# Encoder block: gated FFN, bidirectional mLSTM with convolution mixer, gated FFN

A Trainium2 kernel in Tile, and a series of changes to it. Each change is traced through the code, then its result is given.

The kernel runs a gated feed-forward layer, a mixer that joins a gated convolution with a bidirectional mLSTM in four chunks of 128 tokens, and a second feed-forward layer, over 512 tokens of width 1024. Most weights stream through `rawp` by DMA and are split into high and low F32R parts in `wpool` (12 slots), so that each product with a weight block is three matmuls. In `ffn` the first two column blocks are computed plainly in two token halves; from `PLAIN` on, `w_pair` and `combine_x` prepare a seven-product scheme. All PSUM work shares the tag `ps`, whose 8 slots are the 8 banks. Tile derives slots, semaphores and order from the reads and writes of each tile.

## The inputs

The reference program's inputs, by name, type and shape:

~~~text
x: float32 [1, 512, 1024]
norm_ffn1_pre: float32 [1, 1024]
norm_ffn1_post: float32 [1, 1024]
w_ffn1_in: float32 [1, 1024, 5632]
w_ffn1_out: float32 [1, 2816, 1024]
norm_mix_pre: float32 [1, 1024]
norm_mix_post: float32 [1, 1024]
w_mix_in: float32 [1, 1024, 3088]
conv_w: float32 [1, 3, 512]
conv_b: float32 [1, 512]
gate_i_bias: float32 [1, 8]
gate_f_bias: float32 [1, 8]
mlstm_norm: float32 [1, 512]
w_mix_out: float32 [1, 1024, 1024]
norm_ffn2_pre: float32 [1, 1024]
norm_ffn2_post: float32 [1, 1024]
w_ffn2_in: float32 [1, 1024, 5632]
w_ffn2_out: float32 [1, 2816, 1024]
~~~

## The kernel

This version passes the check below.

~~~python
from contextlib import ExitStack
import concourse.bass as bass
import concourse.tile as tile
from concourse import mybir
from concourse.masks import make_identity
from concourse._compat import with_exitstack
F32 = mybir.dt.float32
F32R = mybir.dt.float32r
BF16 = mybir.dt.bfloat16
AF = mybir.ActivationFunctionType
ALU = mybir.AluOpType
AX = mybir.AxisListType
PSUM = bass.MemoryType.PSUM
P = 128
D = 1024
S = 512
NT = S // P
KD = D // P
DFF = 2816
NF = DFF // P
NH = 4
DK = 64
DV = 128
EPS = 1e-6
NEG = -1e30
TAIL = 5
WARM = 24
WARM2 = 4
ON_POOL = (0, 1)
PLAIN = 2
@with_exitstack
def encoder_kernel(ctx: ExitStack, tc: tile.TileContext, a: dict, out: bass.AP):
    nc = tc.nc
    const = ctx.enter_context(tc.tile_pool(name="const", bufs=1))
    xpool = ctx.enter_context(tc.tile_pool(name="xpool", bufs=NT))
    big = ctx.enter_context(tc.tile_pool(name="big", bufs=13))
    wpool = ctx.enter_context(tc.tile_pool(name="wpool", bufs=12))
    rawp = ctx.enter_context(tc.tile_pool(name="rawp", bufs=4))
    gbp = ctx.enter_context(tc.tile_pool(name="gbp", bufs=2))
    t4p = ctx.enter_context(tc.tile_pool(name="t4p", bufs=2))
    t2p = ctx.enter_context(tc.tile_pool(name="t2p", bufs=6))
    small = ctx.enter_context(tc.tile_pool(name="small", bufs=4))
    psum = ctx.enter_context(tc.tile_pool(name="psum", bufs=8, space=PSUM))
    uid = [0]
    def nm(s):
        uid[0] += 1
        return f"{s}_{uid[0]}"
    def bigt(dt=F32):
        return big.tile([P, 4, 516], dt, tag="big", name=nm("big"))
    def ps():
        return psum.tile([P, 512], F32, tag="ps", name=nm("ps"))
    def t2(dt=F32):
        return t2p.tile([P, 512], dt, tag="t2", name=nm("t2"))
    def t4(dt=F32):
        return t4p.tile([P, 1024], dt, tag="t4", name=nm("t4"))
    def sm(shape, dt=F32, tag="sm"):
        return small.tile(shape, dt, tag=tag, name=nm(tag))
    def f32(ap):
        return ap.bitcast(F32)
    def blk(i, n=P):
        return slice(i * n, (i + 1) * n)
    def ch(v):
        return v.rearrange("p (c t) -> p c t", t=P)
    w1i, w1o = a["w_ffn1_in"][0], a["w_ffn1_out"][0]
    wm, wo = a["w_mix_in"][0], a["w_mix_out"][0]
    w2i, w2o = a["w_ffn2_in"][0], a["w_ffn2_out"][0]
    BG, CG, HC, Q0, K0, V0, O0, GT = 0, 512, 1024, 1536, 1792, 2048, 2560, 3072
    MIXK = (0, 1, 2, 4, 5, 6, 7, 3)
    def cols(w, c0):
        return w[:, c0:c0 + P].rearrange("(k p) f -> p k f", p=P), KD
    def rows(w, r0):
        return w[r0:r0 + P, :], 1
    def one(v):
        return [v[0]], v[1]
    stream = []
    for w_in, w_out in ((w1i, w1o), (w2i, w2o)):
        if w_in is w2i:
            stream += [cols(wm, c) for c in (Q0, Q0 + P, K0, K0 + P)]
            stream += [cols(wm, O0 + i * P) for i in range(4)]
            stream += [cols(wm, CG)]
            stream += [(wm[blk(i, 2 * P), V0:V0 + 512].rearrange("(k p) f -> p k f", p=P), 2) for i in range(4)]
            for i in range(4):
                stream += [cols(wm, c + i * P) for c in ((CG, HC, BG) if i else (HC, BG))]
            stream += [rows(wo, k * P) for k in MIXK[:5]]
        for j in range(NF):
            pair = [cols(w_in, j * P), cols(w_in, DFF + j * P)]
            stream += pair if j < PLAIN else [([v[0] for v in pair], KD)]
        stream += [rows(w_out, k * P) for k in range(NF)]
    stream = [v if isinstance(v[0], list) else one(v) for v in stream]
    loaded, ready = [], []
    pos, done = [0], [0]
    def w_load(n):
        for _ in range(n):
            if pos[0] < len(stream):
                aps, kk = stream[pos[0]]
                pos[0] += 1
                raws = []
                for ap in aps:
                    raw = rawp.tile([P, 1024], F32, tag="raw", name=nm("raw"))
                    nc.sync.dma_start(raw if kk == 1 else raw.rearrange("p (k f) -> p k f", k=kk), ap)
                    raws.append(raw)
                loaded.append((raws, kk))
    def w_pair(g, u):
        def wt(n):
            return wpool.tile([P, 1024], F32R, tag="w", name=nm(n))
        def add(o, a_, b_, op):
            nc.vector.tensor_tensor(out=o, in0=a_, in1=b_, op=op)
        c = (slice(0, 512), slice(512, 1024))
        s1 = t2()
        add(s1, u[:, c[0]], u[:, c[1]], ALU.add)
        add(u[:, c[0]], g[:, c[0]], u[:, c[0]], ALU.subtract)
        gh, gl = wt("whi"), wt("wlo")
        split(gh, gl, g)
        add(g[:, c[0]], s1, g[:, c[0]], ALU.subtract)
        add(g[:, c[1]], g[:, c[1]], g[:, c[0]], ALU.subtract)
        s1w = wt("ws1")
        split(s1w[:, c[0]], s1w[:, c[1]], s1)
        ch_, cl = wt("whi"), wt("wlo")
        split(ch_, cl, g)
        uh, ul = wt("whi"), wt("wlo")
        split(uh, ul, u)
        def q(h_, l_, a_, b_):
            return tuple(v[:, r].rearrange("p (k f) -> p k f", k=KD // 2) for v, r in ((h_, a_), (l_, b_)))
        return {
            1: q(gh, gl, c[0], c[0]), 2: q(gh, gl, c[1], c[1]), 5: q(s1w, s1w, c[0], c[1]),
            6: q(ch_, cl, c[0], c[0]), 3: q(ch_, cl, c[1], c[1]),
            7: q(uh, ul, c[0], c[0]), 4: q(uh, ul, c[1], c[1]),
        }
    def w_split(n):
        for _ in range(n):
            if not loaded:
                w_load(1)
            if not loaded:
                return
            raws, kk = loaded.pop(0)
            if len(raws) == 2:
                ready.append(w_pair(*raws))
                continue
            raw = raws[0]
            hi = wpool.tile([P, 1024], F32R, tag="w", name=nm("whi"))
            lo = wpool.tile([P, 1024], F32R, tag="w", name=nm("wlo"))
            eng = nc.gpsimd if done[0] in ON_POOL else nc.vector
            done[0] += 1
            split(hi, lo, raw, eng)
            if kk > 1:
                hi, lo = (v.rearrange("p (k f) -> p k f", k=kk) for v in (hi, lo))
            ready.append((hi, lo))
    def w_get(ahead=2):
        w_split(max(0, 1 + ahead - len(ready)))
        return ready.pop(0)
    x_t = [xpool.tile([P, D], F32, tag="x", name=f"x{tb}") for tb in range(NT)]
    def x_load(tb, parts=1):
        for i in range(parts):
            h = blk(i, D // parts)
            nc.sync.dma_start(x_t[tb][:, h], a["x"][0, blk(tb), h])
    def gain(name, parts=1):
        g = gbp.tile([P, D], F32, tag="gb", name=nm("gb"))
        for i in range(parts):
            h = blk(i, D // parts)
            nc.sync.dma_start(g[:, h], a[name][:, h].broadcast_to([P, D // parts]))
        return g
    x_load(0, 2)
    x_load(1, 2)
    g_pre = gain("norm_ffn1_pre", 2)
    w_load(2)
    x_load(2)
    x_load(3)
    w_load(2)
    ident = const.tile([P, P], F32, name="ident")
    make_identity(nc, ident)
    nhalf = const.tile([P, 4], F32, name="nhalf")
    nc.gpsimd.memset(nhalf, -0.5)
    warm = const.tile([P, 256], BF16, name="warm")
    nc.gpsimd.memset(warm, 0.0)
    pw = ps()
    for _ in range(WARM):
        nc.tensor.matmul(pw[:, 0:256], warm[:, 0:P], warm, start=True, stop=True)
    def split(hi, lo, src, eng=nc.vector):
        nc.scalar.copy(out=hi, in_=src)
        eng.tensor_tensor(out=lo, in0=src, in1=f32(hi), op=ALU.subtract)
    def rstd(parts, n, mul, tag="rs"):
        w = parts[0].shape[1]
        acc = None
        for p_ in parts:
            t = sm([P, 4], tag=tag)
            if acc is None:
                nc.vector.tensor_scalar(out=t[:, 0:w], in0=p_, scalar1=mul / n, scalar2=mul * EPS, op0=ALU.mult, op1=ALU.add)
            else:
                nc.vector.scalar_tensor_tensor(out=t[:, 0:w], in0=p_, scalar=mul / n, in1=acc, op0=ALU.mult, op1=ALU.add)
            acc = t[:, 0:w]
        r = sm([P, 4], tag=tag)
        nc.gpsimd.tensor_tensor(out=r[:, 0:w], in0=acc, in1=nhalf[:, 0:w], op=ALU.pow)
        return r[:, 0:w]
    junk = const.tile([P, 512], BF16, name="junk")
    def sumsq(src):
        s = sm([P, 1], tag="ss")
        nc.scalar.activation(junk[:, 0:src.shape[1]], src, AF.Square, accum_out=s)
        return s
    def new_xT():
        return [bigt(F32R) for _ in range(2)], [bigt(F32R) for _ in range(2)]
    def new_xq():
        return {"q": {}, "f": {}}
    def xq_tile(xq, key):
        if key not in xq["q"]:
            xq["q"][key] = bigt(F32R)
        return xq["q"][key]
    def xq_hl(xq, key):
        t = xq_tile(xq, key)
        return t[:, :, 0:256], t[:, :, 256:512]
    def flip_q(tb, xs, xq, halves=(0, 1)):
        for b in halves:
            pt = ps()
            for k in range(4):
                nc.tensor.transpose(out=pt[:, blk(k)], in_=xs[:, blk(4 * b + k)], identity=ident)
            hi, lo = xq_hl(xq, (b, tb // 2))
            split(hi[:, :, blk(tb % 2)], lo[:, :, blk(tb % 2)], ch(pt))
            if b not in xq["f"]:
                xq["f"][b] = bigt()
            nc.scalar.copy(xq["f"][b][:, :, blk(tb)], ch(pt))
    def combine_x(xq):
        f = xq["f"]
        h0, h1 = slice(0, 256), slice(256, 512)
        b11, b12, b21, b22 = f[0][:, :, h0], f[0][:, :, h1], f[1][:, :, h0], f[1][:, :, h1]
        def sub(o, a_, b_):
            nc.vector.tensor_tensor(out=o, in0=a_, in1=b_, op=ALU.subtract)
        def put(key, v):
            hi, lo = xq_hl(xq, key)
            split(hi, lo, v)
        v1, v3 = (t4().rearrange("p (k t) -> p k t", k=4) for _ in range(2))
        sub(v1, b12, b11)
        put("t1", v1)
        sub(v3, b22, b12)
        sub(b22, b22, v1)
        put("t2", b22)
        put("t3", v3)
        sub(b21, b21, b22)
        put("t4", b21)
    def pre_norm(tb, g):
        xs = t4()
        r = rstd([sumsq(x_t[tb][:, blk(i, 512)]) for i in range(2)], D, 1.0)
        for i in range(2):
            h = blk(i, 512)
            nc.vector.scalar_tensor_tensor(out=xs[:, h], in0=x_t[tb][:, h], scalar=r, in1=g[:, h], op0=ALU.mult, op1=ALU.mult)
        return xs
    def flip(tb, xs, xT, halves=(0, 1)):
        for b in halves:
            pt = ps()
            for k in range(4):
                nc.tensor.transpose(out=pt[:, blk(k)], in_=xs[:, blk(4 * b + k)], identity=ident)
            split(xT[0][b][:, :, blk(tb)], xT[1][b][:, :, blk(tb)], ch(pt))
    def post_norm(tb, acc, g, mul, after=None):
        t = [t2() for _ in range(2)]
        def weigh(i):
            nc.vector.tensor_tensor(out=t[i], in0=acc[i], in1=g[:, blk(i, 512)], op=ALU.mult)
        s0 = sumsq(acc[0])
        weigh(0)
        r = rstd([s0, sumsq(acc[1])], D, mul)
        weigh(1)
        for i in range(2):
            h = blk(i, 512)
            nc.vector.scalar_tensor_tensor(out=x_t[tb][:, h], in0=t[i], scalar=r, in1=x_t[tb][:, h], op0=ALU.mult, op1=ALU.add)
            if after:
                after(tb, h)
    def xk(xT, hl, k, sl):
        return xT[hl][k // 4][:, k % 4, sl]
    FULL = slice(0, 512)
    def mm_cols(o, w, xT, sl=FULL, hooks=None, i=None):
        hi, lo = w
        n = 0
        for ww, xx in ((hi, 0), (hi, 1), (lo, 0)):
            if hooks and (i, n // KD) in hooks:
                hooks[i, n // KD]()
            for k in range(KD):
                nc.tensor.matmul(o, ww[:, k, :], xk(xT, xx, k, sl), start=n == 0, stop=n == 3 * KD - 1)
                n += 1
    def mm_part(o, w, x, first):
        hi, lo = w
        n = 0
        for ww, xx in ((hi, 0), (hi, 1), (lo, 0)):
            for k in range(4):
                nc.tensor.matmul(o, ww[:, k, :], x[xx][:, k, :], start=first and n == 0, stop=n == 11, skip_group_check=True)
                n += 1
    def ffn(xq, between, finish, mid=None, within=None):
        h = [bigt() for _ in range((NF + 3) // 4)]
        def act(j, pg, pu):
            sg = t2()
            nc.scalar.activation(sg, pg, AF.Silu)
            nc.vector.tensor_tensor(out=h[j // 4][:, j % 4, 0:512], in0=pu, in1=sg, op=ALU.mult)
        def plain(o, w, th, hooks=None, i=None):
            hi, lo = w
            n = 0
            for ww, xx in ((hi, 0), (hi, 1), (lo, 0)):
                if hooks and (i, n // KD) in hooks:
                    hooks[i, n // KD]()
                for k in range(KD):
                    nc.tensor.matmul(
                        o, ww[:, k, :], xq_hl(xq, (k // 4, th))[xx][:, k % 4, :], start=n == 0, stop=n == 3 * KD - 1)
                    n += 1
        ws, pts = [], []
        for i in range(2 * PLAIN):
            ws.append(w_get(min(2, 3 - i) if i < 3 else 1))
            pts.append(ps())
            plain(pts[i][:, 0:256], ws[i], 0, between, i)
        for i in range(2 * PLAIN):
            plain(pts[i][:, 256:512], ws[i], 1)
            if i == 0:
                combine_x(xq)
            if i % 2:
                act(i // 2, pts[i - 1], pts[i])
        h0, h1 = slice(0, 256), slice(256, 512)
        right = {1: (0, 0), 2: (1, 0), 3: (1, 1), 4: "t4", 5: "t1", 6: "t2", 7: "t3"}
        def product(n, w, o, first):
            mm_part(o[:, h0], w[n], xq_hl(xq, right[n]), first)
        def last(j, w, x, c, u):
            product(4, w, x, False)
            hj = h[j // 4][:, j % 4, :]
            nc.vector.tensor_tensor(out=hj[:, h0], in0=x[:, h0], in1=c[:, h0], op=ALU.mult)
        pending = None
        for j in range(PLAIN, NF):
            w = w_get(1 if j < NF - 1 else 2)
            x, y, z = ps(), ps(), ps()
            a_, u, c = t2(), t2(), t2()
            product(1, w, x, True)
            nc.scalar.copy(a_[:, h0], x[:, h0])
            product(5, w, y, True)
            nc.scalar.copy(u[:, h0], y[:, h0])
            if pending:
                last(*pending)
            product(6, w, x, False)
            nc.scalar.copy(a_[:, h1], x[:, h0])
            product(3, w, y, False)
            nc.vector.tensor_tensor(out=c[:, h1], in0=y[:, h0], in1=a_[:, h1], op=ALU.add)
            product(2, w, z, True)
            nc.vector.tensor_tensor(out=c[:, h0], in0=z[:, h0], in1=a_[:, h0], op=ALU.add)
            nc.scalar.activation(c, c, AF.Silu)
            product(7, w, x, False)
            nc.vector.tensor_tensor(out=u[:, h1], in0=x[:, h0], in1=u[:, h0], op=ALU.add)
            nc.vector.tensor_tensor(out=h[j // 4][:, j % 4, h1], in0=u[:, h1], in1=c[:, h1], op=ALU.mult)
            pending = (j, w, x, c, u)
        last(*pending)
        acc = [[ps(), ps()] for _ in range(NT)]
        hs = None
        ks = {}
        def mm_out(tb, half, k, hT, w):
            for hh, ww in ((0, 0), (0, 1), (1, 0)):
                nc.tensor.matmul(
                    acc[tb][half], hT[hh][:, blk(tb)], w[ww][:, blk(half, 512)],
                    start=(k == 0 and hh == 0 and ww == 0), stop=(k == NF - 1 and hh == 1),
                )
        for k in range(NF):
            if k % 2 == 0:
                hs = bigt(F32R)
            hT = (hs[:, 2 * (k % 2), 0:512], hs[:, 2 * (k % 2) + 1, 0:512])
            split(hT[0], hT[1], h[k // 4][:, k % 4, 0:512])
            ks[k] = (hT, w_get(2 if k < NF - TAIL else min(2, NF - 1 - k)))
            if k == 12 and mid:
                mid()
            if k < NF - TAIL:
                for tb in range(NT):
                    for half in range(2):
                        mm_out(tb, half, k, *ks[k])
        for tb in range(NT):
            todo = [(half, k) for half in range(2) for k in range(NF - TAIL, NF)]
            if tb == NT - 1 and mid:
                todo.sort(key=lambda v: v[1])
            for n, (half, k) in enumerate(todo):
                if n == 4 and within:
                    within(tb)
                mm_out(tb, half, k, *ks[k])
            finish(tb, acc[tb])
    xT1 = new_xq()
    xs = [pre_norm(tb, g_pre) for tb in range(2)]
    for b in range(2):
        for tb in range(2):
            flip_q(tb, xs[tb], xT1, (b,))
            if tb == b == 0:
                for i in range(WARM2):
                    nc.tensor.transpose(out=pw[:, 0:P], in_=xs[0][:, blk(i % 4)], identity=ident)
    st1 = {}
    def rest1(tb):
        st1[tb] = pre_norm(tb, g_pre)
    def rows8(rows, base):
        v = ident[0:rows, base:base + 64].rearrange("p (d x) -> p d x", d=2)
        return v[:, :, 0:4]
    selc = const.tile([P, 8], F32, name="selc")
    nc.vector.tensor_tensor(
        out=selc.rearrange("p (d h) -> p d h", d=2), in0=rows8(P, 0), in1=rows8(P, 64), op=ALU.add,
    )
    selp = const.tile([P, 8, DK], F32R, name="selp")
    nc.vector.tensor_copy(selp, selc.broadcast_to([P, 8, DK]))
    pm = const.tile([36, 4], F32, name="pm")
    nc.vector.tensor_reduce(
        out=pm, in_=selc[0:36].rearrange("p (q e) -> p q e", e=2), axis=AX.X, op=ALU.add,
    )
    par = const.tile([36, 2], F32, name="par")
    nc.vector.tensor_reduce(
        out=par, in_=selc[0:36].rearrange("p (q e) -> p e q", e=2), axis=AX.X, op=ALU.add,
    )
    parl = const.tile([36, 2, DK], F32, name="parl")
    nc.vector.tensor_copy(parl, par.broadcast_to([36, 2, DK]))
    vrows = const.tile([20, P], F32, name="vrows")
    nc.sync.dma_start(vrows[0:12], a["conv_w"][0].rearrange("k (c p) -> (k c) p", p=P))
    nc.sync.dma_start(vrows[12:16], a["conv_b"][0].rearrange("(c p) -> c p", p=P))
    nc.sync.dma_start(vrows[16:20], a["mlstm_norm"][0].rearrange("(c p) -> c p", p=P))
    gbias = const.tile([P, 1], F32, name="gbias")
    nc.gpsimd.memset(gbias, 0.0)
    for i, (nme, d) in enumerate((("gate_i_bias", 0), ("gate_i_bias", 1), ("gate_f_bias", 0), ("gate_f_bias", 1))):
        nc.sync.dma_start(
            gbias[32 * i:32 * i + 4, :], a[nme][0, 4 * d:4 * d + 4].rearrange("(p o) -> p o", o=1)
        )
    wg = {}
    def wgates():
        raw = small.tile([P, KD, 16], F32, tag="rawg", name="rawg", bufs=1)
        nc.sync.dma_start(raw, wm[:, GT:GT + 16].rearrange("(k p) f -> p k f", p=P))
        gt = bigt(F32R).rearrange("p q f -> p (q f)")
        nc.gpsimd.memset(f32(gt[:, 0:2048]), 0.0)
        hi, lo = (gt[:, blk(i, 1024)].rearrange("p (k f) -> p k f", k=KD) for i in range(2))
        rv = raw.rearrange("p k (q h) -> p k q h", h=4)
        hv = hi.rearrange("p k (q h) -> p k q h", h=32)
        lv = lo.rearrange("p k (q h) -> p k q h", h=32)
        for q in range(4):
            nc.gpsimd.tensor_copy(out=hv[:, :, q, 0:4], in_=rv[:, :, q, :])
            nc.gpsimd.tensor_tensor(out=lv[:, :, q, 0:4], in0=rv[:, :, q, :], in1=f32(hv[:, :, q, 0:4]), op=ALU.subtract)
        wg[0] = (hi, lo)
    g_post1 = gain("norm_ffn1_post")
    st = {}
    def finish1(tb, acc):
        if tb == 0:
            st["g"] = gain("norm_mix_pre")
            st["xT"] = new_xT()
            st["acc"] = {}
        st["acc"][tb] = acc
        for b in {0: (0,), 1: (1,), 2: (), 3: (2, 3)}[tb]:
            post_norm(b, st["acc"][b], g_post1, 4.0)
            st[b] = pre_norm(b, st["g"])
    def within1(tb):
        if tb >= 2:
            flip(tb - 2, st[tb - 2], st["xT"])
    ffn(xT1, {(1, 0): lambda: rest1(2), (1, 1): lambda: rest1(3), (2, 0): lambda: flip_q(2, st1[2], xT1), (2, 2): lambda: flip_q(3, st1[3], xT1)}, finish1, wgates, within1)
    xT = st["xT"]
    pg, pq0, pq1, pk0, pk1 = pts = [ps() for _ in range(5)]
    jobs = [wg[0]] + [w_get(min(2, 3 - i)) for i in range(4)]
    hooks = {(2, 0): lambda: flip(2, st[2], xT), (4, 2): lambda: flip(3, st[3], xT)}
    for half in range(2):
        for i, (pt, w) in enumerate(zip(pts, jobs)):
            mm_cols(pt[:, blk(half, 256)], w, xT, blk(half, 256), hooks if half == 0 else None, i)
    qk = bigt()
    nc.scalar.mul(qk[:, 0, 0:512], pq0, DK ** -0.5)
    nc.scalar.mul(qk[:, 1, 0:512], pq1, DK ** -0.5)
    nc.scalar.copy(qk[:, 2, 0:512], pk0)
    nc.scalar.copy(qk[:, 3, 0:512], pk1)
    RA, RB = bigt(), bigt()
    nc.gpsimd.memset(RA[0:36, 0:2], 0.0)
    I, F = RA[0:36, 0, 0:512], RA[0:36, 1, 0:512]
    T1, T2 = RA[0:36, 2, 0:512], RA[0:36, 3, 0:512]
    B, A = RB[0:36, 0, 0:512], RB[0:36, 1, 0:512]
    CM, U = RB[0:36, 2, 0:512], RB[0:36, 3, 0:512]
    nc.gpsimd.memset(U, 1.0)
    nc.gpsimd.memset(ch(U)[:, :, 0:1], 0.0)
    HLT = bigt(F32R)
    UHL, IHL = HLT[:, 0, 0:512], HLT[:, 1, 0:512]
    nc.gpsimd.memset(f32(HLT[:, 0:2]), 0.0)
    sel = HLT.rearrange("p q f -> p (q f)")[:, 1032:1032 + 8 * P].rearrange("p (j m) -> p j m", m=P)
    QT = bigt()
    Q1, Q2 = QT[:, 0, 0:512], QT[0:36, 1, 0:512]
    nc.gpsimd.memset(QT[:, 0:2], 0.0)
    gm = const.tile([36, 4, 8], F32, name="gm")
    amax, gsum, mprev, aco = gm[:, 0, 0:4], gm[:, 1, 0:4], gm[:, 2, :], gm[:, 3, 0:4]
    nc.vector.memset(mprev[:, 0:1], NEG)
    sigT = bigt()
    vaug = bigt()
    vv = vaug.rearrange("p c (h e) -> p c h e", e=DV + 1)
    nc.gpsimd.memset(vv[:, :, :, DV:DV + 1], 1.0)
    def rev(v):
        return v[:, ::-1]
    def dirs(fn):
        for d in range(2):
            fn(32 * d, (lambda v: v) if d == 0 else rev)
    def chain1():
        for dst, q in ((F, 2), (I, 0)):
            for d in range(2):
                src = pg[32 * (q + d):32 * (q + d) + 4, :]
                nc.vector.tensor_scalar(
                    out=dst[32 * d:32 * d + 4, :], in0=src if d == 0 else rev(src),
                    scalar1=gbias[32 * (q + d):32 * (q + d) + 4, :], scalar2=None, op0=ALU.add,
                )
        nc.vector.scalar_tensor_tensor(out=T1, in0=F, scalar=-1.0, in1=F, op0=ALU.mult, op1=ALU.min)
        nc.scalar.activation(T1, T1, AF.Exp)
        nc.vector.tensor_scalar(out=T2, in0=T1, scalar1=1.0, scalar2=None, op0=ALU.add)
        nc.scalar.activation(CM, T2, AF.Ln)
        nc.vector.scalar_tensor_tensor(out=T2, in0=T2, scalar=-1.0, in1=T1, op0=ALU.add, op1=ALU.subtract)
        nc.vector.scalar_tensor_tensor(out=F, in0=F, scalar=0.0, in1=CM, op0=ALU.min, op1=ALU.subtract)
        nc.vector.tensor_tensor(out=F, in0=F, in1=T2, op=ALU.add)
        nc.gpsimd.memset(T1, 0.0)
        nc.gpsimd.memset(ch(T1)[:, :, 0:1], NEG)
    def chain2():
        nc.vector.tensor_tensor_scan(out=B, data0=U, data1=F, initial=0.0, op0=ALU.mult, op1=ALU.add)
        nc.vector.tensor_tensor(out=A, in0=I, in1=B, op=ALU.subtract)
        nc.vector.tensor_tensor_scan(out=CM, data0=T1, data1=A, initial=0.0, op0=ALU.add, op1=ALU.max)
        nc.vector.tensor_copy(out=amax, in_=ch(CM)[:, :, P - 1])
        nc.vector.tensor_copy(out=gsum, in_=ch(B)[:, :, P - 1])
        nc.vector.tensor_tensor_scan(out=mprev[:, 1:5], data0=amax, data1=gsum, initial=NEG, op0=ALU.max, op1=ALU.add)
        nc.vector.tensor_tensor(out=ch(U), in0=ch(CM), in1=m4, op=ALU.max)
        nc.vector.tensor_tensor(out=gsum, in0=gsum, in1=mprev[:, 1:5], op=ALU.subtract)
        nc.vector.tensor_tensor(out=aco, in0=gsum, in1=mprev[:, 0:4], op=ALU.add)
        nc.scalar.activation(aco, aco, AF.Exp)
    m4 = mprev[:, 0:4].broadcast_to([36, 4, P])
    def chain3():
        nc.vector.tensor_tensor(out=T2, in0=B, in1=U, op=ALU.add)
        nc.vector.tensor_tensor(out=ch(T1), in0=m4, in1=ch(U), op=ALU.subtract)
        nc.scalar.activation(T1, T1, AF.Exp)
        nc.vector.tensor_tensor(out=ch(CM), in0=ch(A), in1=gsum.broadcast_to([36, 4, P]), op=ALU.add)
        def f_u(p0, r):
            s_ = slice(p0, p0 + 4)
            l_ = slice(64 + p0, 64 + p0 + 4)
            nc.scalar.activation(r(Q1[l_]), T2[s_], AF.Exp, scale=-1.0)
            nc.scalar.activation(r(Q2[s_]), CM[s_], AF.Exp)
            nc.vector.tensor_scalar(out=r(UHL[s_]), in0=U[s_], scalar1=-1.0, scalar2=None, op0=ALU.mult)
            nc.vector.scalar_tensor_tensor(
                out=r(UHL[l_]), in0=U[s_], scalar=-1.0, in1=f32(r(UHL[s_])), op0=ALU.mult, op1=ALU.subtract)
            nc.scalar.copy(out=r(Q1[s_]), in_=A[s_])
        dirs(f_u)
    def chain4():
        def f_e(p0, r):
            s_ = slice(p0, p0 + 4)
            l_ = slice(64 + p0, 64 + p0 + 4)
            nc.scalar.copy(out=r(IHL[s_]), in_=T1[s_])
            nc.vector.tensor_tensor(out=r(IHL[l_]), in0=T1[s_], in1=f32(r(IHL[s_])), op=ALU.subtract)
        dirs(f_e)
        nc.vector.tensor_tensor(
            out=acd, in0=aco.rearrange("p (o c) -> p o c", o=1).broadcast_to([36, 4, 4]),
            in1=pm.broadcast_to([36, 4, 4]), op=ALU.mult,
        )
        nc.vector.tensor_copy(sel, selc.broadcast_to([P, 8, P]))
    acd = const.tile([36, 4, 4], F32, name="acd")
    def gate_o(i, src):
        e = t2()
        nc.scalar.activation(e, src, AF.Exp, scale=-1.0)
        nc.vector.tensor_scalar(out=e, in0=e, scalar1=1.0, scalar2=None, op0=ALU.add)
        nc.vector.reciprocal(out=e, in_=e)
        nc.vector.tensor_scalar(out=sigT[:, i, 0:512], in0=e, scalar1=vec[:, 16 + i:17 + i], scalar2=None, op0=ALU.mult)
    def col(hooks=None):
        pt = ps()
        mm_cols(pt, w_get(), xT, FULL, hooks, 0)
        return pt
    pv = ps()
    nc.tensor.transpose(out=pv[:, 0:20], in_=vrows, identity=ident[0:20, 0:20])
    vec = const.tile([P, 20], F32, name="vec")
    nc.vector.tensor_copy(vec, pv[:, 0:20])
    chain1()
    po = [col()]
    chain2()
    po.append(col())
    gate_o(0, po[0])
    chain3()
    po.append(col())
    gate_o(1, po[1])
    chain4()
    pkn = [ps(), ps()]
    for c in range(NT):
        for pr in range(2):
            nc.tensor.transpose(
                out=pkn[c // 2][:, blk(2 * (c % 2) + pr)], in_=qk[:, 2 + pr, blk(c)], identity=ident,
            )
    cs = {}
    def conv(n, hooks=None):
        i, j = n // 3, n % 3
        pt = col(hooks)
        if j == 0:
            cs[0] = t2()
            nc.scalar.copy(cs[0], pt)
        elif j == 1:
            cg = cs[0]
            nc.vector.tensor_tensor(out=cg, in0=pt, in1=cg, op=ALU.mult)
            acc = cs[1] = t2()
            nc.vector.tensor_scalar(
                out=acc, in0=cg, scalar1=vec[:, 4 + i:5 + i], scalar2=vec[:, 12 + i:13 + i], op0=ALU.mult, op1=ALU.add)
            nc.vector.scalar_tensor_tensor(
                out=acc[:, 1:512], in0=cg[:, 0:511], scalar=vec[:, i:i + 1], in1=acc[:, 1:512], op0=ALU.mult, op1=ALU.add)
            nc.vector.scalar_tensor_tensor(
                out=acc[:, 0:511], in0=cg[:, 1:512], scalar=vec[:, 8 + i:9 + i], in1=acc[:, 0:511], op0=ALU.mult, op1=ALU.add)
        else:
            acc = cs[1]
            nc.vector.tensor_tensor(out=acc, in0=pt, in1=acc, op=ALU.mult)
            split(yc[0][:, i, 0:512], yc[1][:, i, 0:512], acc)
    po.append(col())
    gate_o(2, po[2])
    conv(0)
    pn1, pn2 = ps(), ps()
    pn2v = pn2[:, 0:256].rearrange("p (c r) -> p c r", r=64)
    for c in range(NT):
        nc.tensor.transpose(out=pn1[:, blk(c)], in_=Q1[:, blk(c)], identity=ident)
    for c in range(NT):
        nc.tensor.transpose(out=pn2v[:, c, 0:36], in_=Q2[:, blk(c)], identity=ident[0:36, 0:36])
    nc.tensor.matmul(
        pn2[:, 256:272], parl.rearrange("p e x -> p (e x)"), acd.rearrange("p q c -> p (q c)"),
        start=True, stop=True,
    )
    Ct = bigt()
    Cf = Ct.rearrange("p q f -> p (q f)")
    Cs = Cf[:, 0:12 * 129].rearrange("p (q i e) -> p q i e", q=4, i=3)
    nat1 = Cf[:, 1552:2064].rearrange("p (c r) -> p c r", r=P)
    nc.scalar.copy(nat1, ch(pn1))
    nat2 = const.tile([P, NT, 36], F32, name="nat2")
    nc.scalar.copy(nat2, pn2v[:, :, 0:36])
    acb = const.tile([P, 4, 4], F32, name="acb")
    nc.scalar.copy(acb.rearrange("p q c -> p (q c)"), pn2[:, 256:272])
    gate_o(3, po[3])
    kpt = bigt()
    kp = kpt.rearrange("p q f -> p (q f)")[:, 0:6 * 256].rearrange("p (d i h e) -> p d i h e", d=2, i=3, h=NH)
    def weigh_k():
        for c in range(NT):
            for d in range(2):
                i = c if d == 0 else 3 - c
                if i < 3:
                    nc.vector.tensor_tensor(
                        out=kp[:, d, i],
                        in0=pkn[c // 2][:, blk(c % 2, 256)].rearrange("p (h e) -> p h e", e=DK),
                        in1=nat2[:, c, 32 * d:32 * d + 4].broadcast_to([P, NH, DK]), op=ALU.mult,
                    )
    qt_pair = {}
    def weigh_q():
        for pr in range(2):
            qt = gbp.tile([P, D], F32, tag="gb", name=nm("qt"))
            for d in range(2):
                pi = ps()
                nc.tensor.matmul(
                    pi, selp[:, 4 * d + 2 * pr:4 * d + 2 * pr + 2, :].rearrange("p a b -> p (a b)"), IHL,
                    start=True, stop=True,
                )
                nc.vector.tensor_tensor(out=qt[:, blk(d, 512)], in0=pi, in1=qk[:, pr, 0:512], op=ALU.mult)
            qt_pair[pr] = qt
    wv = [w_get(min(2, 3 - i)) for i in range(4)]
    for tb in range(NT):
        pv_ = ps()
        n = 0
        for k in range(KD):
            hi, lo = wv[k // 2]
            for xx, ww in ((0, hi), (0, lo), (1, hi)):
                nc.tensor.matmul(pv_, xk(xT, xx, k, blk(tb)), ww[:, k % 2, :], start=n == 0, stop=n == 3 * KD - 1)
                n += 1
        nc.scalar.copy(vv[:, tb, :, 0:DV], pv_.rearrange("p (h e) -> p h e", e=DV))
        if tb == 0:
            weigh_k()
            weigh_q()
    ym = (bigt(F32R), bigt(F32R))
    yc = (bigt(F32R), bigt(F32R))
    hs = {}
    def states():
        for d in range(2):
            for pr in range(2):
                pc = ps()
                for i in range(3):
                    c = i if d == 0 else 3 - i
                    for e in range(2):
                        h = 2 * pr + e
                        nc.tensor.matmul(
                            pc[e * DK:(e + 1) * DK, i * 129:(i + 1) * 129], kp[:, d, i, h, :], vv[:, c, h, :],
                            start=True, stop=True,
                        )
                q = 2 * d + pr
                nc.scalar.copy(Cs[:, q, 0, :], pc[:, 0:129])
                for i in (1, 2):
                    nc.vector.scalar_tensor_tensor(
                        out=Cs[:, q, i, :], in0=Cs[:, q, i - 1, :], scalar=acb[:, q, i:i + 1],
                        in1=pc[:, i * 129:(i + 1) * 129], op0=ALU.mult, op1=ALU.add,
                    )
    def head_a(h):
        pr, e = h // 2, h % 2
        es = slice(e * DK, (e + 1) * DK)
        pS = ps()
        for c in range(NT):
            nc.tensor.matmul(pS[:, blk(c)], qk[es, 2 + pr, blk(c)], qk[es, pr, blk(c)], start=True, stop=True)
        E = t4()
        for d in range(2):
            row = 32 * d + h
            pE = ps()
            nc.tensor.matmul(pE, sel[:, 4 * d + h, :], UHL, start=True, stop=True)
            for c in range(NT):
                nc.vector.tensor_scalar(
                    out=E[:, d * 512 + c * P:d * 512 + (c + 1) * P], in0=pE[:, blk(c)],
                    scalar1=nat1[:, c, row:row + 1], scalar2=0.0, op0=ALU.add, op1=ALU.min,
                )
            nc.scalar.activation(E[:, blk(d, 512)], E[:, blk(d, 512)], AF.Exp)
            sgn = 1 if d == 0 else -1
            nc.gpsimd.affine_select(
                out=ch(E[:, blk(d, 512)]), in_=ch(E[:, blk(d, 512)]), compare_op=ALU.is_ge, fill=0.0, base=0,
                pattern=[[0, NT], [sgn, P]], channel_multiplier=-sgn,
            )
            nc.vector.tensor_tensor(out=E[:, blk(d, 512)], in0=pS, in1=E[:, blk(d, 512)], op=ALU.mult)
        hs[h] = E
    def head_b(h):
        pr, e = h // 2, h % 2
        es = slice(e * DK, (e + 1) * DK)
        E = hs[h]
        hsum = t2()
        bank, dest, before = {}, {}, {}
        for d in range(2):
            bank[d] = [ps(), ps()]
            dest[d] = [bank[d][c // 2][:, (c % 2) * 256:(c % 2) * 256 + 129] for c in range(NT)]
            before[d] = [c - 1 if d == 0 else 2 - c for c in range(NT)]
            for c in range(NT):
                nc.tensor.matmul(
                    dest[d][c], E[:, d * 512 + c * P:d * 512 + (c + 1) * P], vv[:, c, h, :],
                    start=c % 2 == 0, stop=before[d][c] < 0, skip_group_check=True,
                )
        for d in range(2):
            for c in range(NT):
                if before[d][c] >= 0:
                    nc.tensor.matmul(
                        dest[d][c], qt_pair[pr][es, d * 512 + c * P:d * 512 + (c + 1) * P],
                        Cs[es, 2 * d + pr, before[d][c], :], start=False, stop=True, skip_group_check=True,
                    )
        for d in range(2):
            row = 32 * d + h
            po_ = bank[d]
            for g in range(2):
                pov = po_[g].rearrange("p (c e) -> p c e", e=256)
                den = sm([P, 2], tag="den")
                nc.vector.scalar_tensor_tensor(
                    out=den, in0=pov[:, :, DV], scalar=-1.0, in1=nat1[:, 2 * g:2 * g + 2, 64 + row], op0=ALU.mult, op1=ALU.max)
                nc.vector.tensor_tensor(out=den, in0=pov[:, :, DV], in1=den, op=ALU.max)
                nc.vector.reciprocal(out=den, in_=den)
                if d == 0:
                    nc.vector.tensor_tensor(
                        out=ch(hsum[:, blk(g, 256)]), in0=pov[:, :, 0:DV], in1=den.broadcast_to([P, 2, DV]), op=ALU.mult,
                    )
                else:
                    for c in range(2):
                        hc = hsum[:, blk(2 * g + c)]
                        nc.vector.scalar_tensor_tensor(
                            out=hc, in0=pov[:, c, 0:DV], scalar=den[:, c:c + 1], in1=hc, op0=ALU.mult, op1=ALU.add,
                        )
        ssq = sm([P, 4], tag="ssq")
        for c in range(NT):
            nc.scalar.activation(junk[:, 0:P], hsum[:, blk(c)], AF.Square, accum_out=ssq[:, c:c + 1])
        r = rstd([ssq], DV, 1.0, tag="den4")
        nc.vector.tensor_tensor(out=ch(hsum), in0=ch(hsum), in1=r.broadcast_to([P, NT, DV]), op=ALU.mult)
        hs[h] = hsum
    def head_c(h):
        pT = ps()
        for c in range(NT):
            nc.tensor.transpose(out=pT[:, blk(c)], in_=hs[h][:, blk(c)], identity=ident)
        y = t2()
        nc.vector.tensor_tensor(out=y, in0=pT, in1=sigT[:, h, 0:512], op=ALU.mult)
        split(ym[0][:, h, 0:512], ym[1][:, h, 0:512], y)
    head_a(0)
    states()
    conv(1)
    conv(2)
    for h in range(NH):
        if h + 1 < NH:
            head_a(h + 1)
        head_b(h)
        if h:
            head_c(h - 1)
        conv(2 * h + 3)
        conv(2 * h + 4)
    conv(11, {(0, 1): lambda: head_c(3)})
    wmo = {}
    for n, k in enumerate(MIXK):
        if n < 5:
            wmo[k] = w_get(0)
        else:
            raw = rawp.tile([P, 1024], F32, tag="raw", name=nm("raw"))
            nc.sync.dma_start(raw, wo[blk(k), :])
            bt = bigt(F32R).rearrange("p q f -> p (q f)")
            split(bt[:, 0:1024], bt[:, 1024:2048], raw)
            wmo[k] = (bt[:, 0:1024], bt[:, 1024:2048])
    g_post2 = gain("norm_mix_post")
    g_pre3 = gain("norm_ffn2_pre")
    xT3 = new_xq()
    xs = {}
    for tb in range(NT):
        acc = [ps(), ps()]
        for half in range(2):
            for n, k in enumerate(MIXK):
                if half and tb and n == 6:
                    flip_q(tb - 1, xs[tb - 1], xT3)
                yy = yc if k < 4 else ym
                for yi, wi in ((0, 0), (0, 1), (1, 0)):
                    nc.tensor.matmul(
                        acc[half], yy[yi][:, k % 4, blk(tb)], wmo[k][wi][:, blk(half, 512)],
                        start=(n == 0 and yi == 0 and wi == 0), stop=(n == 7 and yi == 1),
                    )
        post_norm(tb, acc, g_post2, 1.0)
        xs[tb] = pre_norm(tb, g_pre3)
    g_post3 = gain("norm_ffn2_post")
    def store(tb, h):
        nc.sync.dma_start(out[0, blk(tb), h], x_t[tb][:, h])
    ffn(xT3, {(3, 2): lambda: flip_q(3, xs[3], xT3)}, lambda tb, acc: post_norm(tb, acc, g_post3, 4.0, store))
_INS = [
    "x", "norm_ffn1_pre", "norm_ffn1_post", "w_ffn1_in", "w_ffn1_out", "norm_mix_pre", "norm_mix_post",
    "w_mix_in", "conv_w", "conv_b", "gate_i_bias", "gate_f_bias", "mlstm_norm", "w_mix_out",
    "norm_ffn2_pre", "norm_ffn2_post", "w_ffn2_in", "w_ffn2_out",
]
def kernel(**inputs):
    import numpy as _np
    import concourse.bacc as _bacc
    import concourse.tile as _tile
    from concourse import mybir as _mybir
    from concourse.bass_utils import run_bass_kernel_spmd as _run
    nc = _bacc.Bacc("TRN2", target_bir_lowering=False, num_devices=1, dynamic_dma_scratch_size=1024)
    arrays, args = {}, {}
    for name in _INS:
        a = _np.ascontiguousarray(inputs[name])
        arrays[f"in_{name}_dram"] = a
        args[name] = nc.dram_tensor(
            f"in_{name}_dram", a.shape, _mybir.dt.from_np(a.dtype), kind="ExternalInput"
        ).ap()
    out = nc.dram_tensor("out_0_dram", (1, S, D), F32, kind="ExternalOutput").ap()
    with _tile.TileContext(nc, schedule_with_timeline_sim=True) as tc:
        encoder_kernel(tc, args, out)
    r = _run(nc, [arrays], core_ids=[0])
    return r.results[0]["out_0_dram"]
~~~

## The check

Each version is built for the chip and then run in the instruction-level simulator with its race detector on. The run must end, and the outputs must be finite and agree with the reference within bounds. A version can fail by a data race (a PSUM bank conflict among them), a semaphore race, a deadlock, NaN or inf, wrong values, a read of memory that it has not written, or a refusal by the build. The simulator fills memory that was never written with NaN and refuses most reads of bytes that still belong to an earlier tile. Tile gives a tile its slot at its first write; tiles of one tag take their slots in the order in which the code first writes them, while other ready work may be reordered; a deadlock over slots is found when the kernel is built.

## Change 1, to the kernel above

~~~diff
--- before.py
+++ after.py
@@ -161,7 +161,8 @@
         return g
     x_load(0, 2)
     x_load(1, 2)
-    g_pre = gain("norm_ffn1_pre", 2)
+    g_row = gbp.tile([P, D], F32, tag="gb", name="g_row")
+    nc.sync.dma_start(g_row[0:1, :], a["norm_ffn1_pre"])
     w_load(2)
     x_load(2)
     x_load(3)
@@ -172,9 +173,15 @@
     nc.gpsimd.memset(nhalf, -0.5)
     warm = const.tile([P, 256], BF16, name="warm")
     nc.gpsimd.memset(warm, 0.0)
+    ones = const.tile([1, P], F32, name="ones")
+    nc.gpsimd.memset(ones, 1.0)
     pw = ps()
+    first = [ps() for _ in range(4)]
+    g_pre = [ps() for _ in range(2)]
     for _ in range(WARM):
         nc.tensor.matmul(pw[:, 0:256], warm[:, 0:P], warm, start=True, stop=True)
+    for i in range(2):
+        nc.tensor.matmul(g_pre[i], ones, g_row[0:1, blk(i, 512)], start=True, stop=True)
     def split(hi, lo, src, eng=nc.vector):
         nc.scalar.copy(out=hi, in_=src)
         eng.tensor_tensor(out=lo, in0=src, in1=f32(hi), op=ALU.subtract)
@@ -240,7 +247,8 @@
         r = rstd([sumsq(x_t[tb][:, blk(i, 512)]) for i in range(2)], D, 1.0)
         for i in range(2):
             h = blk(i, 512)
-            nc.vector.scalar_tensor_tensor(out=xs[:, h], in0=x_t[tb][:, h], scalar=r, in1=g[:, h], op0=ALU.mult, op1=ALU.mult)
+            gh = g[i] if isinstance(g, list) else g[:, h]
+            nc.vector.scalar_tensor_tensor(out=xs[:, h], in0=x_t[tb][:, h], scalar=r, in1=gh, op0=ALU.mult, op1=ALU.mult)
         return xs
     def flip(tb, xs, xT, halves=(0, 1)):
         for b in halves:
@@ -298,7 +306,7 @@
                     n += 1
         ws, pts = [], []
         for i in range(2 * PLAIN):
-            ws.append(w_get(min(2, 3 - i) if i < 3 else 1))
+            ws.append(w_get((1, 2, 1, 1)[i]))
             pts.append(ps())
             plain(pts[i][:, 0:256], ws[i], 0, between, i)
         for i in range(2 * PLAIN):
~~~

The change loads norm_ffn1_pre as one row, broadcasts it by matmul into two PSUM tiles in g_pre, declares four ps tiles as first, and alters ffn's w_get lookahead. Two things are to be checked: whether the eight ps slots suffice while g_pre stays live until rest1(3), and whether each pre_norm instruction reads at most one tensor from PSUM.

The tag `ps` has 8 slots of one bank each. A tile takes its slot at its first write, so the four calls behind `first` hold none. First writes run `pw`, two `g_pre`, four startup flips, `pts[0]`: eight. `pw` ends with the `WARM2` transposes, and each flip's `pt` ends with `split` and the `nc.scalar.copy` into `xq["f"]`; these wait for no later bank, so `pts[1]` gets a slot. `rest1(2)` and `rest1(3)`, at (1, 0) and (1, 1), write SBUF tiles only and end `g_pre`. Four `pts` and the four banks of the two remaining flips then make eight.

In `pre_norm`, `in0=x_t[tb][:, h]` and the scalar `r` lie in SBUF. With a list, `gh` is `g[i]`, the only PSUM tensor, which keeps the limit of one that the Trainium skill's PSUM page sets for a VectorE instruction. Each `g_pre[i]` is one complete `start=True, stop=True` group of 512 columns, and it reads only row 0 of `g_row`, which the DMA fills.

Verdict: it passes the check.

Result: the version passed the check.

## Change 2, on top of change 1

~~~diff
--- before.py
+++ after.py
@@ -61,6 +61,10 @@
         return slice(i * n, (i + 1) * n)
     def ch(v):
         return v.rearrange("p (c t) -> p c t", t=P)
+    pinned = [True]
+    def pin(ins):
+        if pinned[0]:
+            tc.keep_in_program_order(ins)
     w1i, w1o = a["w_ffn1_in"][0], a["w_ffn1_out"][0]
     wm, wo = a["w_mix_in"][0], a["w_mix_out"][0]
     w2i, w2o = a["w_ffn2_in"][0], a["w_ffn2_out"][0]
@@ -181,10 +185,10 @@
     for _ in range(WARM):
         nc.tensor.matmul(pw[:, 0:256], warm[:, 0:P], warm, start=True, stop=True)
     for i in range(2):
-        nc.tensor.matmul(g_pre[i], ones, g_row[0:1, blk(i, 512)], start=True, stop=True)
+        pin(nc.tensor.matmul(g_pre[i], ones, g_row[0:1, blk(i, 512)], start=True, stop=True))
     def split(hi, lo, src, eng=nc.vector):
-        nc.scalar.copy(out=hi, in_=src)
-        eng.tensor_tensor(out=lo, in0=src, in1=f32(hi), op=ALU.subtract)
+        pin(nc.scalar.copy(out=hi, in_=src))
+        pin(eng.tensor_tensor(out=lo, in0=src, in1=f32(hi), op=ALU.subtract))
     def rstd(parts, n, mul, tag="rs"):
         w = parts[0].shape[1]
         acc = None
@@ -201,7 +205,7 @@
     junk = const.tile([P, 512], BF16, name="junk")
     def sumsq(src):
         s = sm([P, 1], tag="ss")
-        nc.scalar.activation(junk[:, 0:src.shape[1]], src, AF.Square, accum_out=s)
+        pin(nc.scalar.activation(junk[:, 0:src.shape[1]], src, AF.Square, accum_out=s))
         return s
     def new_xT():
         return [bigt(F32R) for _ in range(2)], [bigt(F32R) for _ in range(2)]
@@ -214,15 +218,17 @@
     def xq_hl(xq, key):
         t = xq_tile(xq, key)
         return t[:, :, 0:256], t[:, :, 256:512]
-    def flip_q(tb, xs, xq, halves=(0, 1)):
+    def flip_q(tb, xs, xq, halves=(0, 1), bank=None):
         for b in halves:
-            pt = ps()
+            pt = bank or ps()
             for k in range(4):
-                nc.tensor.transpose(out=pt[:, blk(k)], in_=xs[:, blk(4 * b + k)], identity=ident)
+                pin(nc.tensor.transpose(out=pt[:, blk(k)], in_=xs[:, blk(4 * b + k)], identity=ident))
             hi, lo = xq_hl(xq, (b, tb // 2))
             split(hi[:, :, blk(tb % 2)], lo[:, :, blk(tb % 2)], ch(pt))
             if b not in xq["f"]:
                 xq["f"][b] = bigt()
+            if bank:
+                return lambda: pin(nc.vector.tensor_copy(xq["f"][b][:, :, blk(tb)], ch(pt)))
             nc.scalar.copy(xq["f"][b][:, :, blk(tb)], ch(pt))
     def combine_x(xq):
         f = xq["f"]
@@ -248,7 +254,8 @@
         for i in range(2):
             h = blk(i, 512)
             gh = g[i] if isinstance(g, list) else g[:, h]
-            nc.vector.scalar_tensor_tensor(out=xs[:, h], in0=x_t[tb][:, h], scalar=r, in1=gh, op0=ALU.mult, op1=ALU.mult)
+            pin(nc.vector.scalar_tensor_tensor(
+                out=xs[:, h], in0=x_t[tb][:, h], scalar=r, in1=gh, op0=ALU.mult, op1=ALU.mult))
         return xs
     def flip(tb, xs, xT, halves=(0, 1)):
         for b in halves:
@@ -288,7 +295,7 @@
             for k in range(4):
                 nc.tensor.matmul(o, ww[:, k, :], x[xx][:, k, :], start=first and n == 0, stop=n == 11, skip_group_check=True)
                 n += 1
-    def ffn(xq, between, finish, mid=None, within=None):
+    def ffn(xq, between, finish, mid=None, within=None, ahead=(2, 2, 1, 1)):
         h = [bigt() for _ in range((NF + 3) // 4)]
         def act(j, pg, pu):
             sg = t2()
@@ -301,14 +308,16 @@
                 if hooks and (i, n // KD) in hooks:
                     hooks[i, n // KD]()
                 for k in range(KD):
-                    nc.tensor.matmul(
-                        o, ww[:, k, :], xq_hl(xq, (k // 4, th))[xx][:, k % 4, :], start=n == 0, stop=n == 3 * KD - 1)
+                    pin(nc.tensor.matmul(
+                        o, ww[:, k, :], xq_hl(xq, (k // 4, th))[xx][:, k % 4, :], start=n == 0, stop=n == 3 * KD - 1))
                     n += 1
         ws, pts = [], []
         for i in range(2 * PLAIN):
-            ws.append(w_get((1, 2, 1, 1)[i]))
+            ws.append(w_get(ahead[i]))
             pts.append(ps())
             plain(pts[i][:, 0:256], ws[i], 0, between, i)
+        pinned[0] = False
+        w_split(1 - len(ready))
         for i in range(2 * PLAIN):
             plain(pts[i][:, 256:512], ws[i], 1)
             if i == 0:
@@ -378,12 +387,16 @@
             finish(tb, acc[tb])
     xT1 = new_xq()
     xs = [pre_norm(tb, g_pre) for tb in range(2)]
-    for b in range(2):
-        for tb in range(2):
-            flip_q(tb, xs[tb], xT1, (b,))
-            if tb == b == 0:
-                for i in range(WARM2):
-                    nc.tensor.transpose(out=pw[:, 0:P], in_=xs[0][:, blk(i % 4)], identity=ident)
+    full = []
+    for tb in range(2):
+        for b in range(2):
+            full.append(flip_q(tb, xs[tb], xT1, (b,), first[2 * tb + b]))
+        if tb == 0:
+            for i in range(WARM2):
+                pin(nc.tensor.transpose(out=pw[:, 0:P], in_=xs[0][:, blk(i % 4)], identity=ident))
+        w_split(1)
+    for fn in full:
+        fn()
     st1 = {}
     def rest1(tb):
         st1[tb] = pre_norm(tb, g_pre)
~~~

The change pins early instructions to program order, gives the first four flips the first banks with deferred copies, and splits two weights earlier. Two things are to be checked: whether every wpool slot awaited by a pinned split is freed by work not ordered behind it, and whether the ps banks held by pw, g_pre and first are released for pts.

The two `w_split(1)` calls leave `ready` at 2. With `ahead` (2, 2, 1, 1), `w_get` then splits one, one, none and one: the third and fourth plain weights, and at `i` = 3 the `w_pair`. Four plain weights hold 8 of 12 wpool slots; `gh`, `gl`, `s1w` and `ch_` take the rest, and `cl`, `uh`, `ul` wait. Slots return when `plain(pts[i][:, 256:512], ws[i], 1)` ends for `ws[0]` and `ws[1]`: four slots for three tiles. That pass is traced after `pinned[0] = False`, and reads keys (0, 1) and (1, 1) from `flip_q(2)` and `flip_q(3)`. Their hooks, (2, 0) and (2, 2), precede the `w_get` of `i` = 3, so the pinned flips stand ahead of the pair.

In `ps`, `pw`, two `g_pre`, four `first` and `pts[0]` make eight. `pw` ends with the `WARM2` transposes, `first` with the copies of `for fn in full:` before `ffn`, and `g_pre` with `rest1(3)` at (1, 1). None of these needs a further bank, so `pts[1]` and its successors get theirs.

Verdict: it passes the check.

Result: the version passed the check.

## Change 3, on top of change 2

~~~diff
--- before.py
+++ after.py
@@ -317,7 +317,6 @@
             pts.append(ps())
             plain(pts[i][:, 0:256], ws[i], 0, between, i)
         pinned[0] = False
-        w_split(1 - len(ready))
         for i in range(2 * PLAIN):
             plain(pts[i][:, 256:512], ws[i], 1)
             if i == 0:
@@ -457,7 +456,13 @@
     def within1(tb):
         if tb >= 2:
             flip(tb - 2, st[tb - 2], st["xT"])
-    ffn(xT1, {(1, 0): lambda: rest1(2), (1, 1): lambda: rest1(3), (2, 0): lambda: flip_q(2, st1[2], xT1), (2, 2): lambda: flip_q(3, st1[3], xT1)}, finish1, wgates, within1)
+    ffn(
+        xT1,
+        {
+            (0, 1): lambda: rest1(2), (0, 2): lambda: rest1(3),
+            (2, 1): lambda: flip_q(2, st1[2], xT1), (3, 0): lambda: flip_q(3, st1[3], xT1),
+        },
+        finish1, wgates, within1, (1, 1, 1, 1))
     xT = st["xT"]
     pg, pq0, pq1, pk0, pk1 = pts = [ps() for _ in range(5)]
     jobs = [wg[0]] + [w_get(min(2, 3 - i)) for i in range(4)]
@@ -715,26 +720,18 @@
         es = slice(e * DK, (e + 1) * DK)
         E = hs[h]
         hsum = t2()
-        bank, dest, before = {}, {}, {}
-        for d in range(2):
-            bank[d] = [ps(), ps()]
-            dest[d] = [bank[d][c // 2][:, (c % 2) * 256:(c % 2) * 256 + 129] for c in range(NT)]
-            before[d] = [c - 1 if d == 0 else 2 - c for c in range(NT)]
-            for c in range(NT):
-                nc.tensor.matmul(
-                    dest[d][c], E[:, d * 512 + c * P:d * 512 + (c + 1) * P], vv[:, c, h, :],
-                    start=c % 2 == 0, stop=before[d][c] < 0, skip_group_check=True,
-                )
-        for d in range(2):
-            for c in range(NT):
-                if before[d][c] >= 0:
-                    nc.tensor.matmul(
-                        dest[d][c], qt_pair[pr][es, d * 512 + c * P:d * 512 + (c + 1) * P],
-                        Cs[es, 2 * d + pr, before[d][c], :], start=False, stop=True, skip_group_check=True,
-                    )
         for d in range(2):
             row = 32 * d + h
-            po_ = bank[d]
+            po_ = [ps(), ps()]
+            for c in range(NT):
+                i = c - 1 if d == 0 else 2 - c
+                o = po_[c // 2][:, (c % 2) * 256:(c % 2) * 256 + 129]
+                nc.tensor.matmul(o, E[:, d * 512 + c * P:d * 512 + (c + 1) * P], vv[:, c, h, :], start=True, stop=i < 0)
+                if i >= 0:
+                    nc.tensor.matmul(
+                        o, qt_pair[pr][es, d * 512 + c * P:d * 512 + (c + 1) * P], Cs[es, 2 * d + pr, i, :],
+                        start=False, stop=True,
+                    )
             for g in range(2):
                 pov = po_[g].rearrange("p (c e) -> p c e", e=256)
                 den = sm([P, 2], tag="den")
~~~

The change removes the w_split after the first pass, moves the rest1 and flip_q hooks, sets the lookahead to (1, 1, 1, 1), and regroups head_b's matmuls. Two things are to be checked: whether the pinned w_pair splits can get their wpool slots without work that flip_q(3) must precede, and whether each head_b group finishes before its bank's next start=True.

Two `w_split(1)` calls leave `ready` at 2. With (1, 1, 1, 1), `w_get` splits none, one, one and one: two more plain weights, then at `i` = 3 the `w_pair`. That call stands before `plain(pts[i][:, 0:256], ws[i], 0, between, i)`, whose hook (3, 0) now runs `flip_q(3)`. The splits of both are pinned, so on VectorE the pair's low-part subtractions precede those of `flip_q(3)`.

Four plain weights hold 8 of 12 wpool slots, and `gh`, `gl`, `s1w`, `ch_` fill the other 4. `split(ch_, cl, g)` must write `cl` and waits for a slot. The earliest release comes in `ws[0]`'s second pass. That pass reads keys (0, 1) and (1, 1), whose second 128 columns `flip_q(3)` writes. Its low-part subtraction is pinned behind the one into `cl`. The circle closes: `cl`, `ws[0]`, `flip_q(3)`, `cl`.

In `head_b` each chunk's `Cs` matmul follows its `E` matmul before the bank's next `start=True`, so that grouping is sound. The schedule stands still inside the first `ffn`.

Verdict: it deadlocks.

Result: the version deadlocked.

~~~text
DeadlockException: Deadlock detected!
Tile raw_99_670 (needed by I-671, InstDMACopy from kernel.py::104) is waiting for a slot of tag 'raw' of pool 'rawp' (bufs=4); all of that tag's slots are held by raw_62_375, raw_63_377, raw_83_560, raw_84_562.
Tile wlo_69_392 (needed by I-394, InstTensorTensor from kernel.py::191) is waiting for a slot of tag 'w' of pool 'wpool' (bufs=12); all of that tag's slots are held by whi_28_196, whi_30_212, whi_52_299, whi_55_328, whi_65_382, whi_68_391, wlo_29_197, wlo_31_213, wlo_53_300, wlo_56_329, wlo_66_383, ws1_67_388.
If the tiles on a line above must be live at the same time, raise bufs= for their tag or give some of them another tag.
  line 830, in kernel: with _tile.TileContext(nc, schedule_with_timeline_sim=True) as tc:
~~~

## Change 4, on top of change 1

~~~diff
--- before.py
+++ after.py
@@ -214,15 +214,17 @@
     def xq_hl(xq, key):
         t = xq_tile(xq, key)
         return t[:, :, 0:256], t[:, :, 256:512]
-    def flip_q(tb, xs, xq, halves=(0, 1)):
+    def flip_q(tb, xs, xq, halves=(0, 1), bank=None):
         for b in halves:
-            pt = ps()
+            pt = bank or ps()
             for k in range(4):
                 nc.tensor.transpose(out=pt[:, blk(k)], in_=xs[:, blk(4 * b + k)], identity=ident)
             hi, lo = xq_hl(xq, (b, tb // 2))
             split(hi[:, :, blk(tb % 2)], lo[:, :, blk(tb % 2)], ch(pt))
             if b not in xq["f"]:
                 xq["f"][b] = bigt()
+            if bank:
+                return lambda: nc.vector.tensor_copy(xq["f"][b][:, :, blk(tb)], ch(pt))
             nc.scalar.copy(xq["f"][b][:, :, blk(tb)], ch(pt))
     def combine_x(xq):
         f = xq["f"]
@@ -378,13 +380,17 @@
             finish(tb, acc[tb])
     xT1 = new_xq()
     xs = [pre_norm(tb, g_pre) for tb in range(2)]
+    full = []
     for b in range(2):
         for tb in range(2):
-            flip_q(tb, xs[tb], xT1, (b,))
+            full.append(flip_q(tb, xs[tb], xT1, (b,), first[2 * b + tb]))
             if tb == b == 0:
                 for i in range(WARM2):
                     nc.tensor.transpose(out=pw[:, 0:P], in_=xs[0][:, blk(i % 4)], identity=ident)
     st1 = {}
+    def copies(i):
+        full[2 * i]()
+        full[2 * i + 1]()
     def rest1(tb):
         st1[tb] = pre_norm(tb, g_pre)
     def rows8(rows, base):
~~~

The change puts the first four flips into the first banks, returns their full-precision copies as closures, and defines copies to run those in pairs. Two things are to be checked: whether the ps slots suffice with the first banks in use, and whether columns 0:256 of both xq["f"] tiles are written before combine_x reads them.

`first` now receives writes. In `ps`, `pw`, two `g_pre`, four `first` and `pts[0]` make eight first writes. `pw` ends with the `WARM2` transposes, the `split` calls read `first` without needing a later bank, and `g_pre` ends with `rest1(3)` at (1, 1). The slots therefore suffice for `pts[1]` and what follows.

Each tile of `xq["f"]` has 512 token columns per row block. With a bank given, `flip_q` leaves at `return lambda: nc.vector.tensor_copy(xq["f"][b][:, :, blk(tb)], ch(pt))`, so the copy for tb = 0 and 1 is a closure kept in `full`. Those closures are called in the body of `copies`. The table handed to `ffn` holds four entries, two of `rest1` and two of `flip_q`, so `copies` is only defined. `flip_q(2)` and `flip_q(3)` take the `nc.scalar.copy` line and write columns 256:384 and 384:512.

`combine_x` sets `b11` to `f[0][:, :, h0]`, columns 0:256, and `sub(v1, b12, b11)` reads it first. Those columns of the tile `f[0]` were never written.

Verdict: it reads memory that it has not written, or goes out of bounds.

Result: the version read memory that it had not written, or went out of bounds.

~~~text
RuntimeError: Attempt to read data for sbuf tensor big_25_183 (id: 33) accessed memory that's uninitialized
~~~

## Change 5, on top of change 2

~~~diff
--- before.py
+++ after.py
@@ -61,9 +61,9 @@
         return slice(i * n, (i + 1) * n)
     def ch(v):
         return v.rearrange("p (c t) -> p c t", t=P)
-    pinned = [True]
+    pinned = {"PE": True, "rest": True}
     def pin(ins):
-        if pinned[0]:
+        if pinned["PE" if ins.ins.engine == nc.tensor.engine else "rest"]:
             tc.keep_in_program_order(ins)
     w1i, w1o = a["w_ffn1_in"][0], a["w_ffn1_out"][0]
     wm, wo = a["w_mix_in"][0], a["w_mix_out"][0]
@@ -169,8 +169,9 @@
     nc.sync.dma_start(g_row[0:1, :], a["norm_ffn1_pre"])
     w_load(2)
     x_load(2)
+    w_load(1)
     x_load(3)
-    w_load(2)
+    w_load(1)
     ident = const.tile([P, P], F32, name="ident")
     make_identity(nc, ident)
     nhalf = const.tile([P, 4], F32, name="nhalf")
@@ -195,14 +196,16 @@
         for p_ in parts:
             t = sm([P, 4], tag=tag)
             if acc is None:
-                nc.vector.tensor_scalar(out=t[:, 0:w], in0=p_, scalar1=mul / n, scalar2=mul * EPS, op0=ALU.mult, op1=ALU.add)
+                pin(nc.vector.tensor_scalar(
+                    out=t[:, 0:w], in0=p_, scalar1=mul / n, scalar2=mul * EPS, op0=ALU.mult, op1=ALU.add))
             else:
-                nc.vector.scalar_tensor_tensor(out=t[:, 0:w], in0=p_, scalar=mul / n, in1=acc, op0=ALU.mult, op1=ALU.add)
+                pin(nc.vector.scalar_tensor_tensor(
+                    out=t[:, 0:w], in0=p_, scalar=mul / n, in1=acc, op0=ALU.mult, op1=ALU.add))
             acc = t[:, 0:w]
         r = sm([P, 4], tag=tag)
         nc.gpsimd.tensor_tensor(out=r[:, 0:w], in0=acc, in1=nhalf[:, 0:w], op=ALU.pow)
         return r[:, 0:w]
-    junk = const.tile([P, 512], BF16, name="junk")
+    junk = const.tile([P, D], BF16, name="junk")
     def sumsq(src):
         s = sm([P, 1], tag="ss")
         pin(nc.scalar.activation(junk[:, 0:src.shape[1]], src, AF.Square, accum_out=s))
@@ -248,9 +251,9 @@
         put("t3", v3)
         sub(b21, b21, b22)
         put("t4", b21)
-    def pre_norm(tb, g):
+    def pre_norm(tb, g, parts=2):
         xs = t4()
-        r = rstd([sumsq(x_t[tb][:, blk(i, 512)]) for i in range(2)], D, 1.0)
+        r = rstd([sumsq(x_t[tb][:, blk(i, D // parts)]) for i in range(parts)], D, 1.0)
         for i in range(2):
             h = blk(i, 512)
             gh = g[i] if isinstance(g, list) else g[:, h]
@@ -293,7 +296,8 @@
         n = 0
         for ww, xx in ((hi, 0), (hi, 1), (lo, 0)):
             for k in range(4):
-                nc.tensor.matmul(o, ww[:, k, :], x[xx][:, k, :], start=first and n == 0, stop=n == 11, skip_group_check=True)
+                pin(nc.tensor.matmul(
+                    o, ww[:, k, :], x[xx][:, k, :], start=first and n == 0, stop=n == 11, skip_group_check=True))
                 n += 1
     def ffn(xq, between, finish, mid=None, within=None, ahead=(2, 2, 1, 1)):
         h = [bigt() for _ in range((NF + 3) // 4)]
@@ -313,11 +317,9 @@
                     n += 1
         ws, pts = [], []
         for i in range(2 * PLAIN):
-            ws.append(w_get(ahead[i]))
+            ws.append(w_get(min(2, 3 - i) if i < 3 else 1))
             pts.append(ps())
             plain(pts[i][:, 0:256], ws[i], 0, between, i)
-        pinned[0] = False
-        w_split(1 - len(ready))
         for i in range(2 * PLAIN):
             plain(pts[i][:, 256:512], ws[i], 1)
             if i == 0:
@@ -338,6 +340,7 @@
             x, y, z = ps(), ps(), ps()
             a_, u, c = t2(), t2(), t2()
             product(1, w, x, True)
+            pinned["PE"] = False
             nc.scalar.copy(a_[:, h0], x[:, h0])
             product(5, w, y, True)
             nc.scalar.copy(u[:, h0], y[:, h0])
@@ -399,7 +402,7 @@
         fn()
     st1 = {}
     def rest1(tb):
-        st1[tb] = pre_norm(tb, g_pre)
+        st1[tb] = pre_norm(tb, g_pre, 1)
     def rows8(rows, base):
         v = ident[0:rows, base:base + 64].rearrange("p (d x) -> p d x", d=2)
         return v[:, :, 0:4]
@@ -457,7 +460,13 @@
     def within1(tb):
         if tb >= 2:
             flip(tb - 2, st[tb - 2], st["xT"])
-    ffn(xT1, {(1, 0): lambda: rest1(2), (1, 1): lambda: rest1(3), (2, 0): lambda: flip_q(2, st1[2], xT1), (2, 2): lambda: flip_q(3, st1[3], xT1)}, finish1, wgates, within1)
+    ffn(
+        xT1,
+        {
+            (0, 1): lambda: rest1(2), (1, 1): lambda: rest1(3),
+            (2, 1): lambda: flip_q(2, st1[2], xT1), (3, 1): lambda: flip_q(3, st1[3], xT1),
+        },
+        finish1, wgates, within1, (1, 1, 1, 0))
     xT = st["xT"]
     pg, pq0, pq1, pk0, pk1 = pts = [ps() for _ in range(5)]
     jobs = [wg[0]] + [w_get(min(2, 3 - i)) for i in range(4)]
@@ -715,26 +724,18 @@
         es = slice(e * DK, (e + 1) * DK)
         E = hs[h]
         hsum = t2()
-        bank, dest, before = {}, {}, {}
-        for d in range(2):
-            bank[d] = [ps(), ps()]
-            dest[d] = [bank[d][c // 2][:, (c % 2) * 256:(c % 2) * 256 + 129] for c in range(NT)]
-            before[d] = [c - 1 if d == 0 else 2 - c for c in range(NT)]
-            for c in range(NT):
-                nc.tensor.matmul(
-                    dest[d][c], E[:, d * 512 + c * P:d * 512 + (c + 1) * P], vv[:, c, h, :],
-                    start=c % 2 == 0, stop=before[d][c] < 0, skip_group_check=True,
-                )
-        for d in range(2):
-            for c in range(NT):
-                if before[d][c] >= 0:
-                    nc.tensor.matmul(
-                        dest[d][c], qt_pair[pr][es, d * 512 + c * P:d * 512 + (c + 1) * P],
-                        Cs[es, 2 * d + pr, before[d][c], :], start=False, stop=True, skip_group_check=True,
-                    )
         for d in range(2):
             row = 32 * d + h
-            po_ = bank[d]
+            po_ = [ps(), ps()]
+            for c in range(NT):
+                i = c - 1 if d == 0 else 2 - c
+                o = po_[c // 2][:, (c % 2) * 256:(c % 2) * 256 + 129]
+                nc.tensor.matmul(o, E[:, d * 512 + c * P:d * 512 + (c + 1) * P], vv[:, c, h, :], start=True, stop=i < 0)
+                if i >= 0:
+                    nc.tensor.matmul(
+                        o, qt_pair[pr][es, d * 512 + c * P:d * 512 + (c + 1) * P], Cs[es, 2 * d + pr, i, :],
+                        start=False, stop=True,
+                    )
             for g in range(2):
                 pov = po_[g].rearrange("p (c e) -> p c e", e=256)
                 den = sm([P, 2], tag="den")
~~~

The change splits pinning into PE and other engines, pins more instructions, moves loads and hooks, squares whole rows in rest1, and regroups head_b's matmuls. Two things are to be checked: whether each head_b group finishes before its bank's next start=True, and whether the pinned w_pair splits before flip_q(3) can get wpool slots without waiting on work that needs flip_q(3).

In `head_b` a bank holds two chunks. For each `c` the `E` matmul opens with `start=True` and the `Cs` matmul, where `i >= 0`, closes with `stop=True` before the next `c`. When the odd chunk clears the bank's written bits, the even chunk's sum is finished, and its data stays.

The two `w_split(1)` calls leave `ready` at 2. `w_get(min(2, 3 - i) if i < 3 else 1)` then splits one, one, none and, at `i` = 3, the `w_pair`; the (1, 1, 1, 0) handed in as `ahead` no longer steers it. `flip_q(3)` sits at hook (3, 1), after that `w_get`. The one assignment that unpins is `pinned["PE"] = False`, so the splits on VectorE stay pinned and the pair's low-part subtractions precede those of `flip_q(3)`.

Four plain weights hold 8 of 12 wpool slots; `gh`, `gl`, `s1w`, `ch_` take 4. `cl` waits for `ws[0]`'s second pass. That pass reads keys (0, 1) and (1, 1), half written by `flip_q(3)`, whose low-part subtraction waits behind the one into `cl`. No slot can ever return.

Verdict: it deadlocks.

Result: the version deadlocked.

~~~text
DeadlockException: Deadlock detected!
Tile raw_95_662 (needed by I-663, InstDMACopy from kernel.py::104) is waiting for a slot of tag 'raw' of pool 'rawp' (bufs=4); all of that tag's slots are held by raw_58_367, raw_59_369, raw_79_552, raw_80_554.
Tile wlo_65_384 (needed by I-386, InstTensorTensor from kernel.py::192) is waiting for a slot of tag 'w' of pool 'wpool' (bufs=12); all of that tag's slots are held by whi_28_196, whi_30_212, whi_39_248, whi_46_286, whi_61_374, whi_64_383, wlo_29_197, wlo_31_213, wlo_40_249, wlo_47_287, wlo_62_375, ws1_63_380.
If the tiles on a line above must be live at the same time, raise bufs= for their tag or give some of them another tag.
  line 834, in kernel: with _tile.TileContext(nc, schedule_with_timeline_sim=True) as tc:
~~~
